# A change to a kernel

A Trainium2 kernel in Tile. Each change is traced through the code before it is run; then its result is given, and at the end why.

## The inputs

From the reference program:

~~~python
D_MODEL = 1024
BATCH = 1
SEQ = 1024
DEPTH = 1
CTX_LEN = 256
GRID_W = 64
MLA_HEADS = 8
NOPE_DIM = 64
ROPE_DIM = 32
V_DIM = 64
QK_DIM = NOPE_DIM + ROPE_DIM
Q_LORA = 256
KV_LORA = 128
MLA_WIDTH = MLA_HEADS * V_DIM
F_GROUPS = 4
F_GROUP_DIM = 128
F_WIDTH = F_GROUPS * F_GROUP_DIM
D_MIX = MLA_WIDTH + F_WIDTH
IN_SPLITS = (Q_LORA, KV_LORA, ROPE_DIM, MLA_WIDTH, F_WIDTH, F_WIDTH)
D_IN = sum(IN_SPLITS)
ROPE_BASE = 10000.0
Q_BLOCK = 128
LN_EPS = 1e-6
DEEPNORM_ALPHA = (2.0 * DEPTH) ** 0.25
DEEPNORM_BETA = (8.0 * DEPTH) ** -0.25
kernel_name = "hybrid_mla_fnet_prefix_block"
_drawn_inputs = setup_inputs
def setup_inputs(seed: int = 0) -> dict:
    key = jax.random.key(seed)
    ks = jax.random.split(key, 20)
    f32 = jnp.float32
    nrm = lambda k, shape, s: jax.random.normal(k, shape, f32) * s
    return {
        "x": nrm(ks[0], (BATCH, SEQ, D_MODEL), 1.0),
        "c": nrm(ks[1], (BATCH, D_MODEL), 1.0),
        "ctx": nrm(ks[2], (BATCH, CTX_LEN, D_MODEL), 1.0),
        "c_ctx": nrm(ks[3], (D_MODEL,), 1.0),
        "w_ada": nrm(ks[4], (DEPTH, D_MODEL, 3 * D_MODEL), 0.5 * D_MODEL ** -0.5),
        "b_ada": nrm(ks[5], (DEPTH, 3 * D_MODEL), 0.02),
        "w_in": nrm(ks[6], (DEPTH, D_MODEL, D_IN), D_MODEL ** -0.5),
        "b_in": nrm(ks[7], (DEPTH, D_IN), 0.02),
        "q_norm_g": 1.0 + nrm(ks[8], (DEPTH, Q_LORA), 0.02),
        "w_q_up": nrm(ks[9], (DEPTH, Q_LORA, MLA_HEADS * QK_DIM), Q_LORA ** -0.5),
        "kv_norm_g": 1.0 + nrm(ks[10], (DEPTH, KV_LORA), 0.02),
        "w_kv_up": nrm(ks[11], (DEPTH, KV_LORA, MLA_HEADS * (NOPE_DIM + V_DIM)), KV_LORA ** -0.5),
        "w_fourier": nrm(ks[12], (DEPTH, F_WIDTH, F_WIDTH), F_WIDTH ** -0.5),
        "b_fourier": nrm(ks[13], (DEPTH, F_WIDTH), 0.02),
        "w_out": nrm(ks[14], (DEPTH, D_MIX, D_MODEL), DEEPNORM_BETA * D_MIX ** -0.5),
        "b_out": nrm(ks[15], (DEPTH, D_MODEL), 0.02),
        "post_ln_g": 1.0 + nrm(ks[16], (DEPTH, D_MODEL), 0.02),
        "post_ln_b": nrm(ks[17], (DEPTH, D_MODEL), 0.02),
    }
def setup_inputs(seed=0):
    import zlib
    import numpy as np
    out = dict(_drawn_inputs(seed))
    spreads = {}
    factors = {'ctx': 8.0,
     'c_ctx': 8.0,
     'b_ada': 8.0,
     'b_in': 8.0,
     'q_norm_g': 8.0,
     'w_q_up': 8.0,
     'kv_norm_g': 8.0,
     'w_kv_up': 3.114,
     'b_fourier': 64.0,
     'b_out': 22.193,
     'post_ln_g': 7.963,
     'post_ln_b': 8.226}
    for name, (base, spread) in spreads.items():
        noise = np.random.default_rng([zlib.crc32(name.encode()), seed]).standard_normal(out[name].shape)
        drawn = base * np.exp(spread * noise) if base else spread * noise
        out[name] = __import__('jax').numpy.asarray(drawn.astype(out[name].dtype))
    for name, factor in factors.items():
        out[name] = (out[name] * factor).astype(out[name].dtype)
    return out
~~~

## The kernel

This version passes the check below. Parts that the changes do not touch are left out, as marked.

~~~python
import math
from contextlib import ExitStack
import numpy as np
import concourse.bass as bass
import concourse.tile as tile
from concourse import mybir
from concourse.masks import make_identity
from concourse._compat import with_exitstack
F32 = mybir.dt.float32
F32R = mybir.dt.float32r
F16 = mybir.dt.float16
I32 = mybir.dt.int32
AF = mybir.ActivationFunctionType
ALU = mybir.AluOpType
AX = mybir.AxisListType
ET = mybir.EngineType
PSUM = bass.MemoryType.PSUM
P = 128
D = 1024
T = 1024
TC = 256
HEADS = 8
QK = 96
EPS = 1e-6
ALPHA = 2.0 ** 0.25
SCALE = 1.0 / math.sqrt(QK)
# ... lines 27 to 34 stand in the diff
LO_CUTS = (((0, 1280, 'p'),), ((0, 1280, 'p'),))
# ... lines 36 to 50 stand in the diff
BP = False
BQ = {"0": False, "1": True, "v": "v"}['0']
BV = False
BACC = {'dynamic_dma_scratch_size': int('1024')}
LIFT = 15.0 * math.log(2.0)
@with_exitstack
def tile_hybrid_block(ctx: ExitStack, tc: tile.TileContext, a, out, dbg=None):
    nc = tc.nc
    const = ctx.enter_context(tc.tile_pool(name="const", bufs=1))
    big = ctx.enter_context(tc.tile_pool(name="big", bufs=NU4))
    small = ctx.enter_context(tc.tile_pool(name="small", bufs=2))
    def u4(shape, dt, name):
        return big.tile(shape, dt, tag="u4", name=name)
    def u5(shape, dt, name):
        return pools["e"].tile(shape, dt, tag="E", name=name, bufs=EB)
    pools = {}
    def tr(name):
        return pools["tr"].tile([P, 512], F32, tag="tr", name=name)
    def split(hi, lo, src, eng=None):
        nc.gpsimd.tensor_scalar(out=hi, in0=src, scalar1=1.0, scalar2=0.0, op0=ALU.mult, op1=ALU.add)
        (eng or nc.vector).tensor_tensor(out=lo, in0=src, in1=hi.bitcast(F32), op=ALU.subtract)
    rest = []
    def hi_v(hi, lo, src):
        nc.vector.tensor_scalar(out=hi, in0=src, scalar1=1.0, scalar2=0.0, op0=ALU.mult, op1=ALU.add)
        rest.append((hi, lo, src))
    def lo_v():
        hi, lo, src = rest.pop()
        nc.vector.tensor_tensor(out=lo, in0=src, in1=hi.bitcast(F32), op=ALU.subtract)
    def value(hi):
        return hi.bitcast(F32) if hi.dtype == F32R else hi
    def split_ps(hi, lo, ps, scale=None):
        if scale is None:
            nc.scalar.activation(out=hi, in_=ps, func=AF.Copy)
            nc.vector.tensor_tensor(out=lo, in0=ps, in1=value(hi), op=ALU.subtract)
        else:
            nc.scalar.activation(out=hi, in_=ps, func=AF.Copy, scale=scale)
            nc.vector.scalar_tensor_tensor(out=lo, in0=ps, scalar=scale, in1=value(hi),
                                           op0=ALU.mult, op1=ALU.subtract)
    def rsqrt(y, v, n):
        hv = small.tile([P, n], F32, tag="rs_v", name="rs_v")
        t = small.tile([P, n], F32, tag="rs_t", name="rs_t")
        nc.scalar.activation(out=t, in_=v, func=AF.Sqrt, bias=eps)
        nc.vector.tensor_scalar(out=hv, in0=v, scalar1=EPS, scalar2=-0.5, op0=ALU.add, op1=ALU.mult)
        nc.vector.reciprocal(out=y, in_=t)
        if n == 1:
            nc.vector.scalar_tensor_tensor(out=t, in0=y, scalar=hv, in1=y, op0=ALU.mult, op1=ALU.mult)
        else:
            nc.vector.tensor_tensor(out=t, in0=y, in1=y, op=ALU.mult)
            nc.vector.tensor_tensor(out=t, in0=t, in1=hv, op=ALU.mult)
        nc.vector.scalar_tensor_tensor(out=y, in0=t, scalar=1.5, in1=y, op0=ALU.add, op1=ALU.mult)
# ... lines 101 to 105 left out
    def dump(name, ap):
        if dbg is not None and name in dbg:
            nc.sync.dma_start(out=dbg[name], in_=ap)
    def mm3(ps, pairs, start=True):
        n = len(pairs)
        for i, (sh, sl, mh, ml) in enumerate(pairs):
            nc.tensor.matmul(ps, lhsT=sh, rhs=mh, start=(start and i == 0), stop=False)
            nc.tensor.matmul(ps, lhsT=sh, rhs=ml, start=False, stop=False)
            nc.tensor.matmul(ps, lhsT=sl, rhs=mh, start=False, stop=(i == n - 1))
# ... lines 115 to 121 left out
    ident = const.tile([P, P], F32, name="ident")
    make_identity(nc, ident)
    sel4 = const.tile([P, 4], F32, name="sel4")
    nc.vector.tensor_tensor(out=sel4[:, 0:2], in0=ident[:, 0:2], in1=ident[:, 32:34], op=ALU.add)
    nc.vector.tensor_tensor(out=sel4[:, 2:4], in0=ident[:, 64:66], in1=ident[:, 96:98], op=ALU.add)
    tr_ctx, ps_ctx, start_ctx = ExitStack(), ExitStack(), ExitStack()
    pools["tr"] = tr_ctx.enter_context(tc.tile_pool(name="ps_tr", bufs=3, space=PSUM, reuse_waits="tile"))
    pools["mm"] = ps_ctx.enter_context(tc.tile_pool(name="ps_mm", bufs=5, space=PSUM, reuse_waits="tile"))
    init = start_ctx.enter_context(tc.tile_pool(name="init", bufs=int("18"), reuse_waits="tile"))
    sc32 = init.tile([P, 8, 32], F32, tag="sc32", name="sc32", bufs=1)
    nc.vector.memset(sc32, 0.0)
    nc.scalar.activation(out=sc32[:, :, 0:2], in_=cc.rearrange("p (k t) -> p k t", t=2), func=AF.Silu)
    def i4(shape, name):
        return init.tile(shape, F32, tag="i4", name=name)
    def mm(name):
        return pools["mm"].tile([P, 512], F32, tag="mm", name=name)
    x_t = [None] * 8
    def load_x(t):
        x_t[t] = i4([P, D], f"x{t}")
        nc.sync.dma_start(out=x_t[t], in_=a["x"][t * P:(t + 1) * P, :])
    w_in = a["w_in"].rearrange("(k p) c -> p k c", p=P)
    class WBlock:
        def __init__(self, col, late=False):
            self.late, self.col, self.hi, self.lo, self.raw = late, col, [None] * 8, [None] * 8, [None] * 2
# ... lines 146 to 148 left out
        def load_half(self, kh):
            raw = i4([P, 4, 256], f"wr{self.col}_{kh}") if self.late else u4([P, 4, 256], F32, f"wr{self.col}_{kh}")
            nc.sync.dma_start(out=raw, in_=w_in[:, 4 * kh:4 * kh + 4, self.col:self.col + 256])
            self.raw[kh] = raw
        def split(self, kh, act=False, k0=0, k1=4):
            if k0 == 0:
                self.parts = (u4([P, 4, 256], F32R, f"wh{self.col}_{kh}"),
                              u4([P, 4, 256], F32R, f"wl{self.col}_{kh}"))
            hi, lo = self.parts
            (split_ps if act else split)(hi[:, k0:k1], lo[:, k0:k1], self.raw[kh][:, k0:k1])
            for k in range(k0, k1):
                self.hi[4 * kh + k] = hi[:, k, :]
                self.lo[4 * kh + k] = lo[:, k, :]
    class WPack:
        def __init__(self, col):
            self.col, self.raw = col, {}
            self.blocks = [WBlock(col + 256 * b) for b in range(3)]
        def load(self, kh, i):
            raw = self.raw[kh, i] = u4([P, 4, 256], F32, f"wr{kh}{i}")
            for k in range(4):
                b0, b1 = max(0, 4 * i - 3 * k), min(3, 4 * i + 4 - 3 * k)
                if b0 < b1:
                    p0 = 3 * k + b0 - 4 * i
                    nc.sync.dma_start(out=raw[:, p0:p0 + b1 - b0, :].rearrange("p b c -> p (b c)"),
                                      in_=w_in[:, 4 * kh + k, self.col + 256 * b0:self.col + 256 * b1])
        def split(self, kh, i, how=None, p0=0, p1=4):
            if p0 == 0:
                self.parts = (u4([P, 4, 256], F32R, f"wh{kh}{i}"), u4([P, 4, 256], F32R, f"wl{kh}{i}"))
            hi, lo = self.parts
            (how or split)(hi[:, p0:p1], lo[:, p0:p1], self.raw[kh, i][:, p0:p1])
            for p in range(p0, p1):
                k, b = divmod(4 * i + p, 3)
                self.blocks[b].hi[4 * kh + k] = hi[:, p, :]
                self.blocks[b].lo[4 * kh + k] = lo[:, p, :]
    mod = const.tile([P, 8, 4], F32, name="mod")
    w_mod = a["w_ada"].rearrange("(k p) (s c) -> p k s c", p=P, s=3)
    GROUPS = [(i,) for i in range(8)]
    ada, ada_ps, ada_rows = {}, {}, {}
    def load_group(g):
# ... lines 188 to 190 left out
        for k0 in range(0, 8, kk):
            w = i4([P, kk, 2, n], f"wada{g}_{k0}")
            for j in range(2):
                nc.sync.dma_start(out=w[:, :, j], in_=w_mod[:, k0:k0 + kk, j, c0:c0 + n])
            for i in range(kk):
                ada[g, k0 + i] = w[:, i]
    def ada_mms(g):
        n = P * len(GROUPS[g])
        ps = ada_ps[g] = tr(f"ada{g}")
# ... lines 200 to 204 left out
        row = small.tile([P, 256], F32, tag="h", name="row", bufs=4)
        nc.scalar.activation(out=row[:, 0:n], in_=ps[:, 0:n], func=AF.Copy)
        ada_rows[g] = row
    def ada_out(g):
        row, pt, m = ada_rows[g], ada_ps[g][:, 256:264], len(GROUPS[g])
        for i in range(m):
            nc.tensor.matmul(pt[:, 4 * i:4 * i + 4], lhsT=row[:, i * P:(i + 1) * P], rhs=sel4, start=True, stop=True)
        pv = pt[:, 0:4 * m].rearrange("p (i j) -> p i j", j=4)
        d0 = GROUPS[g][0]
        dts = slice(d0, d0 + m)
        nc.vector.tensor_tensor(out=mod[:, dts, 0:2], in0=pv[:, :, 0:2],
                                in1=bada[:, d0:d0 + m].unsqueeze(2).to_broadcast([P, m, 2]), op=ALU.add)
# ... lines 217 to 238 left out
    def modulate(tiles, dt, which, hi, lo):
        n = len(tiles) * P
        pt = tr(f"h{which}_{dt}")
# ... lines 242 to 252 left out
    def fm_mms(ps, w, m, half, ks, parts=range(3)):
        cs = slice(m * P, (m + 1) * P)
# ... lines 255 to 260 left out
    def x_tr(half, dt, ts=range(4)):
        if ts[0] == 0:
            xps[half, dt] = tr(f"x{half}_{dt}")
        pt = xps[half, dt]
        for t in ts:
            nc.tensor.transpose(pt[:, t * P:(t + 1) * P], x_t[4 * half + t][:, dt * P:(dt + 1) * P], ident)
    def x_out(half, dt):
        if (half, dt // 2) not in xnT:
            shape, name = [P, 2, 512], f"xnT{half}{dt // 2}"
# ... lines 270 to 291 left out
    def fin(half, dt, gs, parts=range(3)):
# ... lines 293 to 298 left out
    def fin_out(half, g):
        ps, hs, bias = fps[g, half], slice(512 * half, 512 * half + 512), bfm[:, 4 + g:5 + g]
# ... lines 301 to 436 left out
    def load_wt():
        for k2 in range(4):
            raw = i4([P, 2, 416], f"wtr{k2}")
            nc.sync.dma_start(out=raw, in_=w_in[:, 2 * k2:2 * k2 + 2, 0:416])
            wtr.append(raw)
    for b in range(1, 4):
# ... lines 443 to 450 left out
        else:
            for k2 in range(4):
                hi = u4([P, 2, 416], F32R, f"wth{k2}")
                lo = u4([P, 2, 416], F32R, f"wtl{k2}")
# ... lines 455 to 504 left out
    def normalise(t0, t1):
# ... lines 506 to 515 left out
        for t in range(t0, t1, 2):
            src, dst = psb[t // 2][:, :, 384:416], kr[:, t:t + 2, 64:96]
# ... lines 518 to 521 left out
    def latents_t(hf):
        cs = slice(512 * hf, 512 * hf + 512)
        for kt in range(2):
            pt = tr(f"qt{kt}{hf}")
# ... lines 526 to 528 left out
        pt = tr(f"ckt{hf}")
# ... lines 530 to 540 left out
    for kt in range(2):
        raw = u4([P, 768], F32, f"wqr{kt}")
        nc.sync.dma_start(out=raw, in_=a["w_q_up"][kt * P:(kt + 1) * P, :])
        hi = u4([P, 768], F32R, f"wqh{kt}")
        lo = u4([P, 768], F32R, f"wql{kt}")
# ... lines 546 to 585 left out
    def q_mms(t, hg):
        sl = slice(t * P, (t + 1) * P)
        ps = mm(f"qup{t}{hg}")
        cs = slice(384 * hg, 384 * hg + 384)
# ... lines 590 to 598 left out
    with tc.manual_schedule(engines={ET.PE}):
# ... lines 600 to 604 left out
        pt = tr("cktc")
# ... lines 606 to 610 left out
        pools["e"] = mid_ctx.enter_context(tc.tile_pool(name="epool", bufs=2, reuse_waits="tile"))
        qpool = mid_ctx.enter_context(tc.tile_pool(name="qpool", bufs=2, reuse_waits="tile"))
        q_sb = [qpool.tile([P, 4, 8, QK], F32, tag="q", name=f"q_sb{i}") for i in range(2)]
        def tables(nm, NK):
            tabs = []
            for ty in range(2):
                raw = u4([P, 4, NK], F32, f"{nm}r{ty}")
                nc.sync.dma_start(out=raw, in_=a[nm][ty])
                hi, lo = u4([P, 4, NK], F32R, f"{nm}h{ty}"), u4([P, 4, NK], F32R, f"{nm}l{ty}")
# ... lines 620 to 650 left out
    def evac(hi, lo, ps, pool, scale=None):
# ... lines 652 to 670 left out
    def build_kt(pair, c, pool):
        ms = slice(pair * P, (pair + 1) * P)
        n = 512 if c < 2 else 256
        pt = tr(f"kt{pair}{c}")
        src = ((ck_hi[:, 512 * c:512 * c + 512], ck_lo[:, 512 * c:512 * c + 512]) if c < 2
               else (ckc[:, 0, :], ckc[:, 1, :]))
        mm3(pt[:, 0:n], [(wk[:, 0, ms], wk[:, 1, ms], *src)])
        for e in range(2):
            s = (2 * pair + e) % NSET
            if c < 2:
                hi, lo = KTh[s][0:64, 512 * c:512 * c + 512], KTl[s][0:64, 512 * c:512 * c + 512]
            else:
                hi, lo = KTc[s][0:64, 0, :], KTc[s][0:64, 1, :]
            evac(hi, lo, pt[64 * e:64 * e + 64, 0:n], pool)
    V = {}
    def build_v(grp, i2, pool):
        if grp == 0 and i2 % 2 == 0:
            V[grp, i2 // 2] = u4([P, 2, 2, 4, 2, 64], F16, f"V{grp}{i2}")
        elif i2 == 0:
# ... lines 690 to 692 left out
        pt = tr(f"v{grp}{i2}")
        for i in range(2):
            mm3(pt[:, 256 * i:256 * i + 256],
# ... lines 696 to 698 left out
        evac(vt[:, :, 0, :], vt[:, :, 1, :], pt.rearrange("p (a c) -> p a c", c=64), pool)
    QTs = {}
    def build_qt(h, half, pool):
        pt = tr(f"qh{h}{half}")
        for i in range(4):
            nc.tensor.transpose(pt[0:QK, i * P:(i + 1) * P], q_sb[h // 4][:, h % 4, 4 * half + i, :], ident)
        QT = u4([P, 2, 512], F32R, f"QT{h}{half}")
        evac(QT[0:QK, 0, :], QT[0:QK, 1, :], pt[0:QK, :], pool, -SCALE)
        QTs[h, half] = QT
    NSET = 3
    KTh, KTl, KTc = [], [], []
    def key_rope():
        for s in range(NSET):
            KTh.append(u4([P, T], F32R, f"KTh{s}"))
            KTl.append(u4([P, T], F32R, f"KTl{s}"))
            if s == 0:
                c0 = u4([P, 2, 2, TC], F32R, "KTc0")
        KTc.extend([c0[:, 0], c0[:, 1], ckc_k1[:, 1]])
        for hf in range(3):
            n = 4 if hf < 2 else 2
            pt = tr(f"krt{hf}")
            for i in range(n):
                nc.tensor.transpose(pt[0:96, i * P:(i + 1) * P], kr[:, 4 * hf + i, :], ident)
            if hf < 2:
                cs = slice(512 * hf, 512 * hf + 512)
                split_ps(KTh[0][64:96, cs], KTl[0][64:96, cs], pt[64:96, :])
            else:
                split_ps(KTc[0][64:96, 0, :], KTc[0][64:96, 1, :], pt[64:96, 0:256])
    def key_rope_copy(s):
        for dst, src in ((KTh[s], KTh[0]), (KTl[s], KTl[0]), (KTc[s], KTc[0])):
            nc.sync.dma_start(out=dst[64:96].bitcast(F32), in_=src[64:96].bitcast(F32))
    mixf = gf
    pqs = []
    for par in range(2):
        pq = []
        for nt in range(4):
# ... lines 735 to 740 left out
            else:
                if nt % 2 == 0:
                    t2 = pools["e"].tile([P, 2, 2, 2, 4, 64], F32R, tag="ET", name=f"pqs{par}{nt}", bufs=ETB)
                t = t2[:, nt % 2]
            pv = ps.rearrange("p (g t c) -> p t g c", t=2, c=64)
            split_ps(t[:, :, 0], t[:, :, 1], pv)
# ... lines 747 to 749 left out
    nyq = pools["e"].tile([72, 2, 258], F32R, tag="EH", name="nyq", bufs=EHB)
    nc.gpsimd.memset(nyq.bitcast(F32), 0.0)
    wn = pools["e"].tile([72, 2, 512], F32R, tag="EH", name="wn", bufs=EHB)
    for rows, to in ((slice(0, 64), 0), (slice(64, 72), 1)):
        nc.gpsimd.tensor_scalar(out=wn[rows, to], in0=wnr[rows], scalar1=1.0, scalar2=0.0, op0=ALU.mult, op1=ALU.add)
    nc.vector.tensor_tensor(out=wn[64:72, 0], in0=wnr[64:72], in1=wn[64:72, 1].bitcast(F32), op=ALU.subtract)
# ... lines 756 to 761 left out
    for par, NK in enumerate((258, 256)):
# ... lines 763 to 766 left out
        if par == 1:
            tabs.append(tables("to", NK))
# ... lines 769 to 771 left out
        else:
            both = pools["e"].tile([P, 2, 2, 2, NK], F32R, tag="ET", name="ABT1", bufs=ETB)
            AT, BT = both[:, 0], both[:, 1]
        NT_ = nyq[:, par]
        for ty, dst in ((0, AT), (1, BT)):
            tab = tabs[par][ty]
            for gp in range(2):
                ps = mm(f"pd{par}{ty}{gp}")
                cs = slice(P * gp, P * gp + P)
                mm3(ps[:, 0:NK], [(pq[nt][:, ty, 0, cs], pq[nt][:, ty, 1, cs], *tab[nt]) for nt in range(4)])
                split_ps(dst[:, gp, 0, :], dst[:, gp, 1, :], ps[:, 0:NK])
            if ty == 0:
                ps = mm(f"pn{par}")
                for nt in range(4):
                    rows = pq[nt].rearrange("p t h c -> p (t h c)")[:, 512:1024:64]
                    for hl in range(2):
                        nc.tensor.matmul(ps[0:8, 0:NK], lhsT=rows, rhs=tab[nt][hl], start=(nt == 0 and hl == 0),
                                         stop=(nt == 3 and hl == 1))
                for r in (0, 64):
                    nc.scalar.activation(out=NT_[r:r + 8, 0:NK], in_=ps[0:8, 0:NK], func=AF.Copy)
                nc.vector.tensor_tensor(out=NT_[32:40, 0:NK], in0=ps[0:8, 0:NK], in1=value(NT_[0:8, 0:NK]), op=ALU.subtract)
        four.append((AT, BT, NT_))
        if par == 0:
            wsq = small.tile([P, 512], F32R, tag="h", name="wsq", bufs=4)
            nc.scalar.activation(out=wsq, in_=wkr[:, 1, :], func=AF.Square, scale=kg)
            ones = small.tile([P, P], F32R, tag="h", name="ones", bufs=4)
# ... lines 798 to 804 left out
            nc.vector.tensor_scalar(out=vp, in0=vp, scalar1=1e-18, scalar2=2.0 ** -10, op0=ALU.max, op1=ALU.mult)
            nc.vector.tensor_single_scalar(out=vp.bitcast(I32), in_=vp.bitcast(I32), scalar=0x7F800000, op=ALU.bitwise_and)
            nc.vector.reciprocal(out=vscale[:, 1], in_=vp)
        if par == 1:
            vrow = mm("vrow")
            dg = small.tile([P, 512], F32R, tag="h", name="dg", bufs=4)
            for b in range(4):
                nc.vector.tensor_scalar_mul(dg[:, b * P:(b + 1) * P], ident, vscale[:, 1, b:b + 1])
            nc.tensor.matmul(vrow, lhsT=ones, rhs=dg, start=True, stop=True)
            nc.vector.tensor_tensor(out=wkr[:, 1, :], in0=wkr[:, 1, :], in1=vrow, op=ALU.mult)
            split(wv[:, 0, :], wv[:, 1, :], wkr[:, 1, :])
    def fourier_out(par, m, alloc):
        AT, BT, NT_ = four[par]
        NK = (258, 256)[par]
        ms = slice(m * P, (m + 1) * P)
        pa, pb = alloc(f"pa{par}{m}"), alloc(f"pb{par}{m}")
        nc.tensor.matmul(pa[:, 0:NK], lhsT=wn[:, 0, ms], rhs=NT_[:, 0:NK], start=True, stop=False)
        mm3(pa[:, 0:NK], [(wp_hi[:, gp, ms], wp_lo[:, gp, ms], AT[:, gp, 0, :], AT[:, gp, 1, :])
                          for gp in range(2)], False)
        mm3(pb[:, 0:NK], [(wm_hi[:, gp, ms], wm_lo[:, gp, ms], BT[:, gp, 0, :], BT[:, gp, 1, :])
                          for gp in range(2)])
        ta = small.tile([P, 512], F32, tag="h", name="ta", bufs=4)
        nc.scalar.activation(out=ta[:, 0:NK], in_=pa[:, 0:NK], func=AF.Identity, bias=bfo[:, m:m + 1])
        mf = mixf[m]
        if par == 0:
            outs = ((slice(0, 513, 2), 0, 257, ALU.subtract), (slice(1022, 512, -2), 1, 256, ALU.add))
        else:
            outs = ((slice(1, 512, 2), 0, 256, ALU.subtract), (slice(1023, 512, -2), 0, 256, ALU.add))
        for ks, r0, r1, op in outs:
            tf = small.tile([P, 512], F32, tag="h", name="tf", bufs=4)
            nc.vector.tensor_tensor(out=tf[:, r0:r1], in0=ta[:, r0:r1], in1=pb[:, r0:r1], op=op)
            nc.gpsimd.tensor_tensor(out=mf[:, ks], in0=tf[:, r0:r1], in1=mf[:, ks], op=ALU.mult)
        return ta
    if KR == 0:
        first_keys()
    for par, NK in enumerate((258, 256)):
        for m in range(4 if par == 0 else 2):
            ta = fourier_out(par, m, mm)
# ... lines 843 to 851 stand in the diff
            self.grp, self.e = self.h // 4, self.h % 2
# ... lines 853 to 858 stand in the diff
            return QT[0:QK, 0, qs], QT[0:QK, 1, qs]
        def s_lat(self, j, c):
# ... lines 861 to 875 stand in the diff
                nc.scalar.activation(out=self.mx[:, j:j + 1], in_=self.mx[:, 2 + j:3 + j], func=AF.Identity, bias=lift)
            else:
                {"v": nc.vector, "p": nc.gpsimd}[BIA].tensor_scalar(out=self.mx[:, j:j + 1], in0=self.mx[:, 2 + j:3 + j], scalar1=LIFT, scalar2=0.0,
                                    op0=ALU.add, op1=ALU.add)
        def exp(self, j):
            qt = 2 * self.pr + j
            nc.scalar.activation(out=self.E[j], in_=self.E[j], func=AF.Exp, scale=-1.0, bias=self.mx[:, j:j + 1],
                                 accum_out=sums[self.h][:, qt:qt + 1])
        def hi(self, j):
            self.EH[j] = pools["e"].tile([P, 2, 1280], F16, tag="EH", name="EH", bufs=EHB)
            for c0, c1, eng in (HI_LAST if self.n >= NLAST else HI_CUTS)[j]:
                o, i = self.EH[j][:, 0, c0:c1], self.E[j][:, c0:c1]
                if eng == "a":
                    nc.scalar.activation(out=o, in_=i, func=AF.Copy)
                else:
                    {"v": nc.vector, "p": nc.gpsimd}[eng].tensor_scalar(out=o, in0=i, scalar1=1.0, scalar2=0.0,
                                                                        op0=ALU.mult, op1=ALU.add)
        def lo(self, j):
            for c0, c1, eng in (LO_LAST if self.n >= NLAST else LO_CUTS)[j]:
# ... lines 895 to 903 stand in the diff
            po = self.po[:, 0:256]
            tiles = self.ET.rearrange("p j t q -> p (j t) q")
# ... lines 906 to 912 stand in the diff
                    else:
                        g = kt % 2
                        nc.tensor.matmul(po[64 * g:64 * g + 64], lhsT=v[:, 0], rhs=e, start=False,
                                         stop=(kt >= 8), tile_position=(0, 64 * g))
        def pv_top(self):
            mine, other = self.rows()
            self.pvt = small.tile([P, 512], F32, tag="h", name="pvt", bufs=4)
            nc.scalar.activation(out=self.pvt[mine, 0:256], in_=self.po[other, 0:256], func=AF.Copy)
            if RP:
                nc.scalar.activation(out=self.pvt[mine, 256:512], in_=self.po[mine, 0:256], func=AF.Copy)
        def rows(self):
            e = self.e
            return slice(64 * e, 64 * e + 64), slice(64 - 64 * e, 128 - 64 * e)
        def pv_out(self):
            mine, other = self.rows()
            (nc.gpsimd if RP else nc.vector).tensor_tensor(
                out=ats[self.h // 2][mine, 256 * self.pr:256 * self.pr + 256],
                in0=self.pvt[mine, 256:512] if RP else self.po[mine, 0:256], in1=self.pvt[mine, 0:256], op=ALU.add)
    ats, sums, rinv, rbs = {}, {}, {}, {}
    def sum_rows(h):
        rinv[h] = small.tile([P, 8], F32, tag="ri", name="ri", bufs=3)
        nc.vector.reciprocal(out=rinv[h], in_=sums[h])
    def finish_rows(pair, half):
        rb = small.tile([P, 4, 2, 64], F32, tag="h", name="rb", bufs=4)
        for e in range(2):
            o, i = rb[:, :, e, :], rinv[2 * pair + e][:, 4 * half:4 * half + 4].unsqueeze(2).to_broadcast([P, 4, 64])
            if RBE == "a":
                nc.scalar.activation(out=o, in_=i, func=AF.Copy)
            else:
                nc.gpsimd.tensor_scalar(out=o, in0=i, scalar1=1.0, scalar2=0.0, op0=ALU.mult, op1=ALU.add)
        rbs[pair, half] = rb
    def finish_pair(pair, half):
        hs = slice(512 * half, 512 * half + 512)
        rb = rbs[pair, half]
        pt = tr(f"r{pair}{half}")
        for i in range(4):
            nc.tensor.transpose(pt[:, i * P:(i + 1) * P], rb[:, i].rearrange("p a b -> p (a b)"), ident)
        def out():
            nc.vector.scalar_tensor_tensor(out=gm[pair][:, hs], in0=pt, scalar=vscale[:, 0, pair:pair + 1],
                                           in1=gm[pair][:, hs], op0=ALU.mult, op1=ALU.mult)
            {'v': nc.vector, 'p': nc.gpsimd}[GME].tensor_tensor(out=gm[pair][:, hs], in0=ats[pair][:, hs], in1=gm[pair][:, hs], op=ALU.mult)
        on_dve(out)
    ORDER = [4, 5, 6, 7, 0, 1, 2, 3]
    wo, mix, gate = {}, {}, []
    def gate_rows():
        g = u4([P, D], F32, "gate")
# ... lines 959 to 977 stand in the diff
        kt = ORDER[i]
        mh, ml = mix[kt][0][:, sl], mix[kt][1][:, sl]
        wh, wl = wo[kt]
        for st, w in ((mh, wh), (mh, wl), (ml, wh)):
            for c in cuts:
                nc.tensor.matmul(ps[c], lhsT=st, rhs=w[:, c[0]:c[1]], start=(i == 0 and st is mh and w is wh),
# ... lines 984 to 993 stand in the diff
    for h in range(HEADS - 1):
        if h % 2:
            for c in range(3):
                fills[4 * h + FT['k'][c]].append(lambda c=c, p=(h + 1) // 2: build_kt(p, c, BP))
        for hf in range(2):
            fills[4 * h + FT['q'][hf]].append(lambda hf=hf, h1=h + 1: build_qt(h1, hf, BQ))
        if h % 2:
            p = h // 2
            fills[4 * h + FT['r']].append(lambda p=p: (finish_rows(p, 0), finish_rows(p, 1)))
            for hf in range(2):
                fills[4 * h + FT['p'][hf]].append(lambda hf=hf, p=p: finish_pair(p, hf))
    for i, n in enumerate(FT['v']):
        fills[n].append(lambda i=i: build_v(1, i, BV))
    fills[FT['g']].append(gate_rows)
    pairs = {n: Pair(n) for n in range(NP)}
    def start_head(h):
        if h % 2 == 0:
# ... lines 1011 to 1018 stand in the diff
    warm = small.tile([P, 1], F32, tag="warm", name="warm")
    nc.scalar.activation(out=warm, in_=ta[:, 0:1], func=AF.Exp, scale=0.0)
    p0 = pairs[0]
    with tc.manual_schedule(engines={ET.PE}):
        VA, VB = eval('(1,3)')
        for i2 in range(VA):
            build_v(0, i2, False)
        p0.s_lat(0, 0)
        p0.s_lat(0, 1)
        p0.s_lat(0, 2)
        for i2 in range(VA, VB):
            build_v(0, i2, False)
        p0.max_lat(0)
        p0.bias(0)
        p0.exp(0)
        if "h0'" not in SEQ:
            p0.hi(0)
        if "l0'" not in SEQ:
            p0.lo(0)
        p0.s_lat(1, 0)
        p0.s_lat(1, 1)
        p0.s_lat(1, 2)
        for i2 in range(VB, 3):
            build_v(0, i2, False)
        p0.max_lat(1)
        p0.bias(1)
        p0.exp(1)
        if "h1'" not in SEQ:
            p0.hi(1)
        if "l1'" not in SEQ:
            p0.lo(1)
        for m in range(2, 4):
            fourier_out(1, m, tr)
    for m in range(4):
        dump(f"mixf{m}", mixf[m])
    with tc.manual_schedule(engines={{'P': ET.PE, 'V': ET.DVE, 'A': ET.Activation, 'G': ET.Pool, 'S': ET.SP}[c] for c in MAN}):
        for n in range(NP + LAG):
            nxt, prv = pairs.get(n + 1), pairs.get(n - LAG)
            h = n // 4
            if nxt is not None and (n + 1) % 4 == 0:
                start_head((n + 1) // 4)
# ... lines 1060 to 1069 stand in the diff
                if op[-1] == "'":
# ... lines 1071 to 1077 stand in the diff
                        if len(op) == 2 or op[2] == "abc"[hf]:
                            who.s_lat(k, hf)
                elif c == "m":
                    who.max_lat(k)
                elif c == "t":
                    who.bias(k)
                elif c == "x":
                    who.exp(k)
                elif op == "ga" or op == "gv":
                    for ab in ("a" if op == "ga" else "av"):
# ... lines 1088 to 1093 stand in the diff
                    who.lo(k)
                elif c == "P":
                    lst = PVL[int(op[1])]
                    who.pv(lst, first=lst[0] == 0, last=lst[-1] == 9)
                elif c == "R":
                    who.pv_out() if op == "Rv" else who.pv_top()
                elif c == "f":
                    if fill:
                        late["on"] = n > 0
                        fill.pop(0)()
                        late["on"] = False
                elif c == "s":
# ... lines 1106 to 1114 stand in the diff
            while fill:
                fill.pop(0)()
            for ab in "av":
# ... lines 1118 to 1124 stand in the diff
                sum_rows(HEADS - 1)
                for hf in range(2):
                    finish_rows(HEADS // 2 - 1, hf)
                    finish_pair(HEADS // 2 - 1, hf)
    for m in range(4):
        dump(f"mixa{m}", gm[m])
    mid_ctx.close()
    tail = ctx.enter_context(tc.tile_pool(name="tail", bufs=8, reuse_waits="tile"))
    def tl(name):
# ... lines 1134 to 1141 stand in the diff
    nc.gpsimd.tensor_tensor(out=bo, in0=bo, in1=gate[0], op=ALU.mult)
    lng = tl("lng")
    nc.sync.dma_start(out=lng, in_=a["post_ln_g"].to_broadcast([P, D]))
    lnb = tl("lnb")
    nc.sync.dma_start(out=lnb, in_=a["post_ln_b"].to_broadcast([P, D]))
    def finish(t, ps):
        sl = slice(t * P, (t + 1) * P)
        xr = tl(f"xr{t}")
        nc.sync.dma_start(out=xr, in_=a["x"][sl, :])
        nc.vector.scalar_tensor_tensor(out=xr, in0=xr, scalar=ALPHA, in1=bo, op0=ALU.mult, op1=ALU.add)
        st = small.tile([P, 3, 6], F32, tag="bnf", name="bnf")
        for j, c in enumerate(ps):
            cs = slice(*c)
            nc.vector.tensor_tensor(out=xr[:, cs], in0=ps[c], in1=xr[:, cs], op=ALU.add)
            nc.vector.bn_stats(out=st[:, j, :], in_=xr[:, cs])
        mv = small.tile([P, 2], F32, tag="mvf", name="mvf")
        nc.vector.bn_aggr(out=mv, in_=st[:, 0:len(ps), :])
        rs = small.tile([P, 1], F32, tag="rsf", name="rsf")
        if t == 7:
            nm = small.tile([P, 1], F32, tag="nmf", name="nmf")
            nc.vector.tensor_scalar(out=nm, in0=mv[:, 0:1], scalar1=-1.0, scalar2=0.0, op0=ALU.mult, op1=ALU.add)
        rsqrt(rs, mv[:, 1:2], 1)
        for c in ps:
            cs = slice(*c)
            if t == 7 and c[0] >= 512:
                nc.scalar.activation(out=xr[:, cs], in_=xr[:, cs], func=AF.Identity, bias=nm)
                nc.gpsimd.tensor_tensor(out=xr[:, cs], in0=xr[:, cs], in1=lng[:, cs], op=ALU.mult)
                continue
            nc.vector.scalar_tensor_tensor(out=xr[:, cs], in0=xr[:, cs], scalar=mv[:, 0:1], in1=lng[:, cs],
                                           op0=ALU.subtract, op1=ALU.mult)
        for c in ps:
            cs = slice(*c)
            nc.vector.scalar_tensor_tensor(out=xr[:, cs], in0=xr[:, cs], scalar=rs, in1=lnb[:, cs],
                                           op0=ALU.mult, op1=ALU.add)
            nc.sync.dma_start(out=out[sl, cs], in_=xr[:, cs])
    for t in range(3):
        if t not in pss:
# ... lines 1179 to 1185 stand in the diff
    for t in range(3, 7):
        ps = po_t(t)
        for i in range(8):
# ... lines 1189 to 1195 stand in the diff
    finish(7, ps)
    at_ctx.close()
def _constants():
    n = np.arange(512, dtype=np.float64)
    s = 1.0 / math.sqrt(1024 * 128)
    c = np.arange(128)[:, None]
    j = np.arange(64)[None, :]
    ct = np.cos(2 * np.pi * ((c * j) % 128) / 128) * s
    ct[:, 0] *= 0.5
    st = np.sin(2 * np.pi * ((c * j) % 128) / 128) * s
    st[:, 0] = np.where(np.arange(128) % 2 == 0, 1.0, -1.0) * s
    dft = np.concatenate([ct, st], 1).astype(np.float32)
    def tab(k):
        ang = 2 * np.pi * ((n[:, None] * k[None, :]) % 1024) / 1024
        t = np.stack([np.cos(ang), np.sin(ang)])
        return np.ascontiguousarray(t.reshape(2, 4, 128, -1).transpose(0, 2, 1, 3)).astype(np.float32)
    to = tab(2.0 * np.arange(256) + 1)
# ... lines 1213 to 1217 left out
    cs = np.cos(ang.astype(np.float64))
    sn = np.sin(ang.astype(np.float64))
    lay = lambda t: np.ascontiguousarray(t.reshape(8, 128, 32).transpose(1, 0, 2)).astype(np.float32)
    return {"dft": dft, "to": to, "te": te, "rcos": lay(np.concatenate([cs, cs], 1)),
            "rsin": lay(np.concatenate([-sn, sn], 1))}
def _layout(inputs):
# ... lines 1224 to 1228 left out
    d = {
        "x": i["x"][0], "ctx": i["ctx"][0],
        "cols": np.concatenate([
            np.stack([i["c"][0].reshape(8, 128).T, i["c_ctx"].reshape(8, 128).T], 2).reshape(128, 16),
            i["b_ada"][0, 0:2048].reshape(16, 128).T, b_in[416:1952].reshape(12, 128).T,
            i["q_norm_g"][0].reshape(2, 128).T, i["kv_norm_g"][0].reshape(128, 1),
            i["b_fourier"][0].reshape(4, 128).T], 1),
# ... lines 1236 to 1240 left out
        "w_out": i["w_out"][0], "b_out": i["b_out"], "post_ln_g": i["post_ln_g"], "post_ln_b": i["post_ln_b"],
# ... lines 1242 to 1244 left out
def kernel(**inputs):
# ... lines 1246 to 1250 left out
    for name, v in arrays.items():
        feed[f"in_{name}_dram"] = v
        aps[name] = nc.dram_tensor(f"in_{name}_dram", v.shape, mybir.dt.from_np(v.dtype), kind="ExternalInput").ap()
# ... lines 1254 to 1258 left out
~~~

## The check

Each version is built for the chip and then run in the instruction-level simulator with its race detector on. The run must end, and the outputs must be finite and agree with the reference within bounds. A version can fail by a data race, a semaphore race, a deadlock, NaN or inf, wrong values, a read of memory that it has not written, or a refusal by the build. The simulator fills memory that was never written with NaN and refuses most reads of bytes that still belong to an earlier tile. Tile gives a tile its slot at its first write; tiles of one tag take their slots in the order in which the code first writes them, while other ready work may be reordered; a deadlock over slots is found when the kernel is built.

## Change 1, to the kernel above

~~~diff
--- before.py
+++ after.py
@@ -27,8 +27,10 @@
 NU4 = int('30')
 PVT = '1' == '1'
 RP = '0' == '1'
-MAN = 'P'
-SEQ = "ga S0 h1' l1' f P0 P1 ga Ra Rv m0 t0 s x0 s h0 l0 S1b S1c E0 E3 gv S1a m1 t1 f gv E2 x1 E1".split()
+MAN = 'PVAGS'
+ON_PE = set()
+KCUT = ((0, 1, 2, 3), (4, 5, 6, 7), (8, 9))
+SEQ = "gv S0a S0c S0b x1' f m0 ga h1' P0 S1b P1 S1a S1c t0 x0 Ra gv m1 f l1' t1 Rv h0 l0 ga s s".split()
 PVL = eval('[[0,1,2,3,4],[5,6,7,8,9]]')
 TABP = eval('(("to", 0),)')
 HI_CUTS = (((0, 1280, 'a'),), ((0, 1280, 'a'),))
@@ -36,15 +38,15 @@
 RBE = 'p'
 GME = 'p'
 BIA = 'v'
-SEQ2 = "S0c S0a h1' E1 l1' P0 S0b S1c P1 ga Ra Rv m0 t0 x0 h0 s s l0 ga S1b E0 E3 f gv S1a m1 t1 f gv E2 x1".split() or SEQ
+SEQ2 = "gv S0a S0c S0b x1' f m0 ga h1' E P0 S1b P1 E E S1a S1c t0 x0 Ra gv m1 f l1' t1 s Rv h0 l0 ga s s s".split()
 NSEQ2 = int('30')
 NLAST = int('28')
 HI_LAST = HI_CUTS
 LO_LAST = LO_CUTS
-LATE = eval('(30, 31, 32, 33)')
+INSIDE = (((4, 18, 20), (5, 22, 23), (6, 26, 26), (7, 28, 29)), ((0, 30, 31), (1, 31, 32)))
 NHI = int('8')
 EB = int('3')
-FT = eval("{'k': [0, 0, 1], 'q': [1, 2], 'r': 4, 'p': [5, 5], 'v': [14, 14, 15, 15, 15], 'g': 22, 's': [24, 27]}")
+FT = eval("{'k': [0, 0, 1], 'q': [1, 2], 'r': 4, 'p': [5, 5], 'v': [11, 14, 15, 16, 17], 'g': 18}")
 ETB = int('3')
 LAG = int('2')
 EHB = int('3')
@@ -843,9 +845,9 @@
     ps_ctx.close()
     tr_ctx.close()
     at_ctx = ExitStack()
-    pools["tr"] = at_ctx.enter_context(tc.tile_pool(name="ps_tr2", bufs=2, space=PSUM, reuse_waits="tile"))
+    pools["tr"] = at_ctx.enter_context(tc.tile_pool(name="ps_tr2", bufs=3, space=PSUM, reuse_waits="tile"))
     ps_s = at_ctx.enter_context(tc.tile_pool(name="ps_s", bufs=1, space=PSUM, reuse_waits="tile"))
-    SS = [ps_s.tile([P, 1536], F32, tag=f"SS{j}", name=f"SS{j}") for j in range(2)]
+    SA = ps_s.tile([P, 2560], F32, tag="SS", name="SS")
     class Pair:
         def __init__(self, n):
             self.n, self.h, self.pr = n, n // 4, n % 4
@@ -853,6 +855,7 @@
             self.E, self.EH, self.ET = [None, None], [None, None], None
             self.mx = None
             self.po = None
+            self.pt = {}
         def q(self, j):
             QT = QTs[self.h, self.pr // 2]
             qs = slice(((2 * self.pr + j) % 4) * P, ((2 * self.pr + j) % 4) * P + P)
@@ -861,15 +864,15 @@
             s = self.h % NSET
             if c < 2:
                 cs = slice(512 * c, 512 * c + 512)
-                k, o = (KTh[s][0:QK, cs], KTl[s][0:QK, cs]), 512 * c
+                k, o = (KTh[s][0:QK, cs], KTl[s][0:QK, cs]), 1536 * j + 512 * c
             else:
-                k, o = (KTc[s][0:QK, 0, :], KTc[s][0:QK, 1, :]), 1024
-            mm3(SS[j][:, o:o + k[0].shape[-1]], [(*self.q(j), *k)])
+                k, o = (KTc[s][0:QK, 0, :], KTc[s][0:QK, 1, :]), 1024 + 256 * j
+            mm3(SA[:, o:o + k[0].shape[-1]], [(*self.q(j), *k)])
         def max_lat(self, j):
             if j == 0:
                 self.mx = small.tile([P, 4], F32, tag="mx", name="mx")
             self.E[j] = u5([P, 1280], F32, "E")
-            nc.vector.tensor_scalar(out=self.E[j], in0=SS[j][:, 0:1280], scalar1=0.0, scalar2=3e38,
+            nc.vector.tensor_scalar(out=self.E[j], in0=SA[:, 1280 * j:1280 * j + 1280], scalar1=0.0, scalar2=3e38,
                                     op0=ALU.add, op1=ALU.min, accum_out=self.mx[:, 2 + j:3 + j])
         def bias(self, j):
             if BIA == "a":
@@ -895,9 +898,27 @@
                 cs = slice(c0, c1)
                 {"v": nc.vector, "p": nc.gpsimd}[eng].tensor_tensor(
                     out=self.EH[j][:, 1, cs], in0=self.E[j][:, cs], in1=self.EH[j][:, 0, cs], op=ALU.subtract)
-            if j == 0:
+            self.weights_t()
+            nc.sync.dma_start(out=self.ET[:, j], in_=self.EH[j].rearrange("p l k -> p (l k)"), transpose=True)
+        def weights_t(self):
+            if self.ET is None:
                 self.ET = pools["e"].tile([P, 2, 20, P], F16, tag="ET", name="ET", bufs=ETB)
-            nc.sync.dma_start(out=self.ET[:, j], in_=self.EH[j].rearrange("p l k -> p (l k)"), transpose=True)
+        def on_pe(self, j):
+            return (self.n, j) in ON_PE
+        def e_tr(self, j, c):
+            self.weights_t()
+            kts = KCUT[c]
+            pt = self.pt[j, c] = tr("et")
+            for i, kt in enumerate(kts):
+                nc.tensor.transpose(pt[:, i * P:(i + 1) * P], self.E[j][:, kt * P:(kt + 1) * P], ident)
+        def e_out(self, j, c, what="av"):
+            k0, n = KCUT[c][0], len(KCUT[c])
+            pt = self.pt[j, c][:, 0:n * P].rearrange("p (k q) -> p k q", q=P)
+            hi, lo = self.ET[:, j, k0:k0 + n], self.ET[:, j, 10 + k0:10 + k0 + n]
+            if "a" in what:
+                nc.scalar.activation(out=hi, in_=pt, func=AF.Copy)
+            if "v" in what:
+                nc.vector.tensor_tensor(out=lo, in0=pt, in1=hi, op=ALU.subtract)
         def pv(self, kts, first=False, last=False):
             if first:
                 self.po = tr("pv")
@@ -906,7 +927,7 @@
             for hl in range(2):
                 for kt in kts:
                     v = V[self.grp, kt // 4][:, kt // 2 % 2, kt % 2, self.h % 4]
-                    t, d = 10 * hl + kt, 20
+                    t, d = 10 * hl + kt, 20 + (kt + 2) % 10 - kt
                     e = tiles[:, t:t + d + 1:d, :]
                     if hl == 0:
                         nc.tensor.matmul(po, lhsT=v.rearrange("p l c -> p (l c)"), rhs=e, start=(kt == 0), stop=False)
@@ -959,19 +980,24 @@
         for j in range(2):
             nc.sync.dma_start(out=g[:, 512 * j:512 * j + 512], in_=gsum[j:j + 1, :].to_broadcast([P, 512]))
         gate.append(g)
-    def prep(kt, alloc=None, n=1, parts=None):
-        raw = alloc(f"wor{kt}") if alloc else u4([P, D], F32, f"wor{kt}")
-        nc.sync.dma_start(out=raw, in_=a["w_out"][kt * P:(kt + 1) * P, :])
-        part = parts or (lambda name: u4([P, D], F32R, name))
-        wo[kt] = (part(f"woh{kt}"), part(f"wol{kt}"))
-        mix[kt] = (part(f"mh{kt}"), part(f"ml{kt}"))
+    raws = {}
+    def load_wo(kt, alloc=None):
+        raws[kt] = alloc(f"wor{kt}") if alloc else u4([P, D], F32, f"wor{kt}")
+        nc.sync.dma_start(out=raws[kt], in_=a["w_out"][kt * P:(kt + 1) * P, :])
+    def prep(kt, n=2, part=None, how=None):
+        part = part or (lambda name: u4([P, D], F32R, name))
+        how = how or split
         src = mixf[kt - 4] if kt >= 4 else gm[kt]
         cs = [slice(D // n * i, D // n * (i + 1)) for i in range(n)]
         def gated(c):
-            nc.vector.tensor_tensor(out=raw[:, c], in0=raw[:, c], in1=gate[0][:, c], op=ALU.mult)
+            nc.vector.tensor_tensor(out=raws[kt][:, c], in0=raws[kt][:, c], in1=gate[0][:, c], op=ALU.mult)
+        def parts(to, name, c, x):
+            if kt not in to:
+                to[kt] = (part(f"{name}h{kt}"), part(f"{name}l{kt}"))
+            how(to[kt][0][:, c], to[kt][1][:, c], x[:, c])
         return ([lambda c=c: gated(c) for c in cs]
-                + [lambda c=c: split(wo[kt][0][:, c], wo[kt][1][:, c], raw[:, c]) for c in cs]
-                + [lambda c=c: split(mix[kt][0][:, c], mix[kt][1][:, c], src[:, c]) for c in cs])
+                + [lambda c=c: parts(wo, "wo", c, raws[kt]) for c in cs]
+                + [lambda c=c: parts(mix, "m", c, src) for c in cs])
     HALVES = ((0, 512), (512, 1024))
     def out_mms(ps, t, i, cuts=HALVES):
         sl = slice(t * P, (t + 1) * P)
@@ -984,10 +1010,11 @@
                                  stop=(i == 7 and st is ml))
     def po_t(t):
         if t % 4 < 2:
-            return {c: SS[t % 4][:, c[0]:c[1]] for c in HALVES}
+            o = 1536 * (t % 4)
+            return {c: SA[:, o + c[0]:o + c[1]] for c in HALVES}
         if t % 4 == 2:
             return {c: tr(f"o{t}{c[0]}") for c in HALVES}
-        return {c: SS[c[0] // 512][:, 1024:1536] for c in HALVES}
+        return {HALVES[0]: SA[:, 1024:1536], HALVES[1]: tr(f"o{t}")}
     NP = 4 * HEADS
     fills = {n: [] for n in range(NP + LAG)}
     fills[0] = [lambda: build_qt(0, 1, False)] + [lambda i2=i2: build_v(0, i2, False) for i2 in range(3, 5)]
@@ -1011,8 +1038,8 @@
             ats[h // 2] = u4([P, T], F32, f"at{h}")
         sums[h] = small.tile([P, 8], F32, tag="sums", name="sums")
     steps, pss = [], {}
-    early = {(0, 0): (0, 0), (0, 1): (0, 1), (1, 0): (1, 0), (1, 1): (1, 1)}
-    done = {}
+    early = [(t, i) for i in range(len(INSIDE[0])) for t in range(2)]
+    done = set()
     start_head(0)
     key_rope_copy(1)
     key_rope_copy(2)
@@ -1060,10 +1087,12 @@
             if n % 4 == 3 and n < NP - 1:
                 sum_rows(n // 4)
             fill = fills[n]
-            if n in FT['s']:
-                steps += prep(4 + FT['s'].index(n), n=2)
-            if n in LATE:
-                steps += prep(ORDER[2 + LATE.index(n)])
+            for kt, r, _ in INSIDE[0] + INSIDE[1]:
+                if n == r:
+                    load_wo(kt)
+            for kt, _, r in INSIDE[0] + INSIDE[1]:
+                if n == r:
+                    steps += prep(kt, how=split_ps if n >= NP - 2 else None)
             for op in (SEQ2 if n >= NSEQ2 else SEQ):
                 k = int(op[1]) if len(op) > 1 and op[1].isdigit() else 0
                 who, c = nxt, op[0]
@@ -1071,7 +1100,9 @@
                     who = pairs.get(n)
                 if c in "PR":
                     who = prv
-                if c in "SCmtxhlPR" and who is None:
+                if c in "SCmtxhlPRTU" and who is None:
+                    continue
+                if c in "hlTU" and who.on_pe(k) != (c in "TU"):
                     continue
                 if c == "S":
                     for hf in range(3):
@@ -1088,6 +1119,10 @@
                         for f in late[ab]:
                             f()
                         late[ab].clear()
+                elif c == "T":
+                    who.e_tr(k, "abc".index(op[2]))
+                elif c == "U":
+                    who.e_out(k, "abc".index(op[2]))
                 elif c == "h":
                     who.hi(k)
                 elif c == "l":
@@ -1106,9 +1141,9 @@
                     if steps:
                         steps.pop(0)()
                 elif c == "E":
-                    if (n - NP + 1, k) in early:
-                        done[n] = done.get(n, -1) + 1
-                        t, i = early[n - NP + 1, done[n]]
+                    if n >= NP - 1 and early:
+                        t, i = early.pop(0)
+                        done.add((t, i))
                         if t not in pss:
                             pss[t] = po_t(t)
                         out_mms(pss[t], t, i)
@@ -1118,7 +1153,7 @@
                 for f in late[ab]:
                     f()
                 late[ab].clear()
-            if n == NP - 1 or n == NP + LAG - 1:
+            if n == NP + LAG - 1:
                 while steps:
                     steps.pop(0)()
             if n == NP + LAG - 1:
@@ -1134,8 +1169,9 @@
         return tail.tile([P, D], F32, tag="tl", name=name)
     def tw(name):
         return tail.tile([P, D], F32R, tag="tw", name=name)
-    for kt in ORDER[2 + len(LATE):]:
-        for step in prep(kt, tl, parts=tw if kt in ORDER[-2:] else None):
+    for kt in ORDER[sum(map(len, INSIDE)):]:
+        load_wo(kt, tl)
+        for step in prep(kt, 1, tw, split_ps):
             step()
     bo = tl("bo")
     nc.sync.dma_start(out=bo, in_=a["b_out"].to_broadcast([P, D]))
@@ -1179,7 +1215,7 @@
             pss[t] = po_t(t)
     for i in range(8):
         for t in range(3):
-            if (t, i) not in early.values():
+            if (t, i) not in done:
                 out_mms(pss[t], t, i)
     for t in range(3):
         finish(t, pss[t])
@@ -1189,7 +1225,7 @@
             out_mms(ps, t, i)
         finish(t, ps)
     ps = dict(zip(((0, 512), (512, 768), (768, 1024)),
-                  (tr("o70"), SS[1][:, 1024:1280], SS[0][:, 0:256])))
+                  (tr("o70"), SA[:, 1024:1280], SA[:, 0:256])))
     for c in ps:
         for i in range(8):
             out_mms(ps, 7, i, (c,))
~~~

### Trace

1. Hunks in order.
- Constants: `MAN` goes from `'P'` to `'PVAGS'`. `SEQ`/`SEQ2` are rewritten, `INSIDE` replaces `LATE`, and `FT` moves the group-1 V builds and the gate. `KCUT` and an empty `ON_PE` are new.
- PSUM: `ps_tr2` gets 3 slots, and one `SA` of 2560 fp32 replaces `SS0`/`SS1`.
- `Pair`: gains `pt`. `s_lat` and `max_lat` index `SA`. `weights_t`, `on_pe`, `e_tr` and `e_out` are new, and `pv` has a new stride `d`.
- `prep` is split into `load_wo` and `prep`, with parts made at the step.
- `po_t` takes `SA` ranges. `early` is a list and `done` a set.
- Loop: new load and prep points, ops T and U, a new E rule, and a drain only at the last trip.
- Tail: uses `load_wo` and `prep(kt, 1, tw, split_ps)`, the test `not in done`, and `SA` slices for t=7.

2. PSUM space. `tr` takes 3 banks and `SA` takes 2560*4 = 10240 B, which is 5 banks. The sum is 8, exactly the eight banks. The pools before them are closed by `ps_ctx.close()` and `tr_ctx.close()`.

3. Score layout. With j=0, c=0,1,2 land at 0, 512 and 1024..1280. With j=1, c=0,1 land at 1536 and 2048, and c=2 at 1280..1536. Each output stays inside one bank. `SA[:, 1280 * j:1280 * j + 1280]` covers exactly those columns. Bank 2 holds both c=2 blocks; does the start of the second harm the first? The PSUM page of the Trainium skill says `first_mm` clears bits and not data. The first group is complete by then, so the values survive. The bank shared by a PE write and the DVE read is ordered by the framework's tracking of banks.

4. Key order in `pv`. For j=1, E tiles 0 and 1 are keys 8 and 9, and tiles 2..9 are keys 0..7, so key kt stands at (kt+2)%10. `d = 20 + (kt + 2) % 10 - kt` gives these pairs:
- kt=0, hl=0: t=0 and 22.
- kt=5: 5 and 27.
- kt=8: d=12, so 8 and 20.
- kt=7, hl=1: 17 and 39, with stop 40.
Two elements result each time and they match. Row sums do not depend on the order.

5. Transposed weights. `weights_t` makes `ET` once per pair at the first `lo`. `ON_PE` is empty, so for h and l the test `who.on_pe(k) != (c in "TU")` is False != False and they run. T and U never appear in either sequence, so `tr("et")` is never used.

6. Steps. kt 4 is prepped at n=20 with 6 steps at two `s` a trip, and ends at 22. kt 5 runs 23 to 25 and kt 6 runs 26 to 28. kt 7 does 2 steps at 29 and 4 at 30, because `SEQ2` has four `s`. kt 0 and kt 1 finish by 33. The gate comes from `fills[18]`, before the first gated step at 20. E starts at n=31 with three per trip, so the 8 entries of `early` need only kt 4..7, all done at 30. By n=31 `nxt` is None and pair 31's scores were read by m1 at n=30, so `SA` is free for `po_t(0)` and `po_t(1)`. `gm[0]` and `gm[1]` are finished at 9 and 17.

7. Rings. For E with 3 slots, at m1 the live tiles are E1(n), E0(n+1) and E1(n+1). For ET with 3, at l0 the live ones are n-1, n and n+1, since P0 and P1 of n-2 come earlier. `tr` holds po and two fills; po is freed by `Rv` and fills by gv or the flush at the end of the trip. V group 1 is built by n=17 and first read by `pv` at n=18. No cycle shows. The full `u4` count cannot be formed, since some `u4` allocations are left out.

8. Is every stage of each pair run exactly once? For pair n+1, trip n runs S0, m0, t0, x0, h0, l0, S1, m1 and t1. Trip n+1 runs `x1'`, `h1'` and `l1'` on `pairs.get(n)`. Pairs 1 to 31 therefore get each stage once. Pair 31's primed ops run at n=31.

9. Pair 0 comes from the prologue instead. There `hi(1)` and `lo(1)` are guarded by `if "h1'" not in SEQ` and `if "l1'" not in SEQ`. The line `p0.exp(1)` has no guard, and no hunk touches it. The old `SEQ` had plain `x1`, which acts on pair n+1, so the old pair 0 got it once. The new `SEQ` has `x1'`. At n=0 the prime selects `pairs.get(0)`, k=1, and `who.exp(k)` runs. Before it only gv and the S0 ops for pair 1 are traced, so `h1'` reads the tile after the second exp.

10. Values of that second exp. It is `out=self.E[j], in_=self.E[j], func=AF.Exp, scale=-1.0, bias=self.mx[:, j:j + 1]`. The queries carry `-SCALE`, so the minimum is minus the largest score and `mx` = LIFT - max, LIFT being about 10.4. The first pass gives exp(score - max + 10.4), which lies in 0..32768. The second gives exp(mx - E), at most exp(10.4 - max).

11. How large is max? The gain 8 on `q_norm_g` and 8 on `w_q_up` give q entries near 64. The gain 8 on `kv_norm_g` and 3.114 on `w_kv_up` give k entries near 25. Over 64 dimensions divided by sqrt(96) the score spread is about 8*64*25/9.8, roughly 1300. The maximum over 1280 keys is thousands. exp(10.4 - thousands) underflows to 0 in fp32 for every key of nearly all 128 rows.

12. The result travels on. `accum_out=sums[self.h][:, qt:qt + 1]` with qt=1 rewrites `sums[0][:, 1]` as 0. `nc.vector.reciprocal(out=rinv[h], in_=sums[h])` in `sum_rows(0)` gives inf. `finish_rows(0, 0)` broadcasts it and `finish_pair(0, 0)` transposes it on PE against `ident`. By either reading the result is non-finite: inf times the identity's zeros is NaN, or a clean inf meets `ats` rows that are 0, since hi and lo are 0. `gm[0]` feeds the output projection.

13. Remaining places. In the tail, t=7 uses `tr("o70")` with bank 2 and bank 0, three separate banks. `not in done` skips only what ran. `split_ps` there reads SBUF on ACT and DVE, which is legal.

14. Weighing. The doubled exp on pair 0, j=1 is certain on every schedule. Its sums are exactly zero at these input scales, so inf or NaN is expected rather than finite wrong values. A slot deadlock at build through the five manual engines and `u4` would come earlier, but it is only possible and no printed line shows it. The forecast is a non-finite value from the reciprocal of the zero sum.

Verdict before the run: it produces NaN or inf (chance of passing: 4 in 100).

### Result

The version read memory that it had not written, or went out of bounds.

~~~text
RuntimeError: Attempt to read data for sbuf tensor sums_2686 (id: 331) accessed memory that's partially uninitialized
~~~

## Trying a fix

The message says that a tile `sums` was read with some bytes unwritten. Each `exp` fills one column through `accum_out`. Before the change plain `x1` in trip 2 gave pair 3 its column 7, and `sum_rows(0)` opened trip 3. The new `x1'` in `SEQ` runs on `pairs.get(n)`, so column 7 comes in trip 3, after `sum_rows` has read all eight. Heads 0 to 6 share this. A repair must put each reciprocal after its head's last `x1'`, yet before `finish_rows`, a fill four trips after the head starts. The start of trip 4, 8, ... 28 is such a place, and keeps the new sequence. Step 9's unguarded `p0.exp(1)` is a separate fault, mended with the guard that its neighbours have.

~~~diff
--- before.py
+++ after.py
@@ -1070,5 +1070,6 @@
         p0.max_lat(1)
         p0.bias(1)
-        p0.exp(1)
+        if "x1'" not in SEQ:
+            p0.exp(1)
         if "h1'" not in SEQ:
             p0.hi(1)
@@ -1085,6 +1086,6 @@
             if nxt is not None and (n + 1) % 4 == 0:
                 start_head((n + 1) // 4)
-            if n % 4 == 3 and n < NP - 1:
-                sum_rows(n // 4)
+            if n % 4 == 0 and 0 < n < NP:
+                sum_rows(n // 4 - 1)
             fill = fills[n]
             for kt, r, _ in INSIDE[0] + INSIDE[1]:
~~~

All eight columns are written before each reciprocal, and pair 0 gets its second exponential once, in trip 0. Two `sums` slots suffice: head 2 first writes in trip 7, after head 0 was read in trip 4. `rinv` is ready before `finish_rows` in trip 8. The three `E` slots still turn over. The remaining risk is a later fault in the output projection or a race that the early stop hid; the printed code shows none. Chance of passing: 77 in 100.

The patched version passed the check.

The run confirms that the two hunks together pass in the simulator; the patched version was not run on a chip. The later `sum_rows` cures the reported fault. The guard on `p0.exp(1)` removes a double exponential, but no run tested either hunk alone. The reciprocals of heads 0 to 6 move one trip later, that of head 7 stays in the last trip, and the new sequences stay whole. The fill with `finish_rows` is not four trips after the start of every head: it stands in trips 8, 16 and 24 for the head pairs 0/1, 2/3 and 4/5, and heads 6 and 7 are finished in the last trip without a fill. The end of trip 3, 7, ... 27, after the ops, is another place for it.

## Why change 1 failed

The deciding rule is no read before the first write, and it comes from the message; the order comes from the code. Before the change, plain `x1` acted one pair ahead, which kept the whole-tile reciprocal behind the last column.

A chip would be harmed (not run): the code's order takes the reciprocal of old bytes for the last 128 queries of heads 0 to 6, and `finish_pair` scales by it.

The trace in hindsight. The forecast was wrong: it expected a non-finite value, while the run stopped on unwritten `sums`. Step 8 placed `x1'` in trip n+1 for pair n+1 but never set `sum_rows` beside it. Step 12 is false in "`nc.vector.reciprocal(out=rinv[h], in_=sums[h])` in `sum_rows(0)` gives inf": that instruction also reads a column not yet written, so it is refused first. Step 14 repeats this in "The forecast is a non-finite value from the reciprocal of the zero sum".

The double exponential of step 9 is real in the code but was not shown by the failing run. Step 7 could not form the `u4` count from the printed lines; the build got through, which settles that deadlock doubt.

To carry over. When a schedule string moves a write to a later trip, find every reader that needs the bytes it writes, inside the string or outside it, and check that each still comes after that write. Here the pair to check is the last of a head, which fills the last column.
